# Transformer block: retention plus three-branch attention, output projection, convolutional gated FFN

A Trainium2 kernel in Tile, and a series of changes to it. Each change is traced through the code, then its result is given.

The kernel runs one block over 512 tokens of width 1024, splitting most matmul operands into a float32r high part and a residual. `fetch` streams weights through `pieces` in order: `sync` loads `raw`, ScalarE copies it to `wh`, VectorE or GpSimd subtracts to give `wl`, and `nextw` hands out the pairs by index. Projections go through `chunk`, a generator that accumulates four token blocks in `acc` banks. Attention units alternate `soft` and `out` inside `weave`, which advances the generator `filler` (retention and the first steps of the output projection) between their operations. Tiles share the slots of their tag, and the tracked dependencies, the slot releases and the pacing edges of `pe.note` order the engines.

## The inputs

The reference program's inputs, by name, type and shape:

~~~text
x: float32 [1, 512, 1024]
norm_mix_pre: float32 [1, 1024]
w_in: float32 [1, 1024, 2840]
ret_gn_w: float32 [1, 512]
cmp_k_pos: float32 [1, 32, 64]
cmp_k_w1: float32 [1, 2048, 256]
cmp_k_w2: float32 [1, 256, 64]
cmp_v_pos: float32 [1, 32, 64]
cmp_v_w1: float32 [1, 2048, 256]
cmp_v_w2: float32 [1, 256, 64]
w_out: float32 [1, 1024, 1024]
norm_mix_post: float32 [1, 1024]
norm_ffn_pre: float32 [1, 1024]
ffn_w_up: float32 [1, 1024, 5632]
ffn_conv: float32 [1, 3, 5632]
ffn_w_down: float32 [1, 2816, 1024]
norm_ffn_post: float32 [1, 1024]
~~~

## The kernel

This version passes the check below.

~~~python
from contextlib import ExitStack
import numpy as np
import concourse.bacc as bacc
import concourse.bass as bass
import concourse.tile as tile
from concourse import mybir
F32 = mybir.dt.float32
F32R = mybir.dt.float32r
AF = mybir.ActivationFunctionType
ALU = mybir.AluOpType
AX = mybir.AxisListType
P = 128
D = 1024
S = 512
NT = 4
KT = 8
DFF = 2816
NF = DFF // P
NCMP = 31
NEG = -1e30
RH = 4
LOOKAHEAD = 2
TLS = True
SCALE = "ADAA"
ORDER = (0, 1, 2, 3)
QUANTA = (3, 4, 5, 5)
PRE = 6
def _rope_tables(pos, dim):
    inv = 1.0 / (10000.0 ** (np.arange(0, dim, 2, dtype=np.float32) / np.float32(dim)))
    ang = pos.astype(np.float32)[:, None] * inv.astype(np.float32)[None, :]
    c, s = np.cos(ang).astype(np.float32), np.sin(ang).astype(np.float32)
    return np.concatenate([c, c], 1), np.concatenate([-s, s], 1)
class _Pack:
    def __init__(self):
        self.parts, self.off, self.n = [], {}, 0
    def add(self, name, a):
        a = np.ascontiguousarray(a, dtype=np.float32).reshape(P, -1)
        self.off[name] = (self.n, a.shape[1])
        self.parts.append(a)
        self.n += a.shape[1]
    def array(self):
        return np.ascontiguousarray(np.concatenate(self.parts, 1))
def _constants():
    pk = _Pack()
    pk.add("ident", np.eye(P))
    c, s = _rope_tables(np.arange(S), 64)
    pk.add("C", c.reshape(NT, P, 64).transpose(1, 0, 2))
    pk.add("S", s.reshape(NT, P, 64).transpose(1, 0, 2))
    i = np.arange(P)
    tri = np.zeros((P, S))
    tri[:, S - P:] = np.where(i[None, :] <= i[:, None], 0.0, NEG)
    pk.add("mask", tri)
    pk.add("rmask", np.where(i[:, None] <= i[None, :], 1.0, 0.0))
    end = np.arange(32) * 16 + 31
    tok = np.arange(S).reshape(NT, P).T
    ok = end[None, None, :] <= tok[:, :, None]
    pk.add("cadd", np.where(ok, 0.0, NEG))
    pk.add("cmul", np.where(ok, 1.0, 0.0))
    gam = 1.0 - 2.0 ** (-5.0 - np.arange(RH, dtype=np.float64))
    pk.add("ks", gam[None, :] ** (-(i[:, None] + 1.0)) / 8.0)
    xi = gam[None, :] ** (i[:, None] + 1.0)
    pk.add("xi", xi)
    pk.add("xi2", xi * xi)
    pk.add("gC", np.stack([np.repeat(gam[2 * p:2 * p + 2] ** 128.0, 64) for p in range(2)], 1))
    cc, cs = _rope_tables(np.tile(end, 4), 64)
    pk.add("Cc", cc)
    pk.add("Sc", cs)
    return pk
def _layout(inp):
    f = lambda n: np.asarray(inp[n])
    x = f("x")[0]
    d = {"x": np.ascontiguousarray(x)}
    d["xT"] = np.ascontiguousarray(x.T.reshape(4, 2, P, S).transpose(0, 2, 1, 3))
    w = f("w_in")[0]
    o = np.cumsum([0, 256, 256, 512, 512, 512, 128, 128, 128, 128, 128, 128, 24])
    rq, rk, rv, rg, nq, kcm, vcm, ksl, vsl, kwn, vwn, ng = [w[:, o[i]:o[i + 1]] for i in range(12)]
    def kpack(m, n):
        k, c = m.shape
        return np.ascontiguousarray(m.reshape(k // (P * n), n, P, c).transpose(0, 2, 1, 3))
    for name, cols in (("w_rg", [rg]), ("w_k", [ksl, kwn, kcm, vcm]), ("w_v", [vsl, vwn, ng]),
                       ("w_nq", [nq]), ("w_rqk", [rq, rk]), ("w_rv", [rv])):
        d[name] = kpack(np.concatenate(cols, 1), 2)
    for kv in "kv":
        m = f(f"cmp_{kv}_w1")[0].reshape(2, 16, 64, 256).transpose(0, 2, 1, 3).reshape(P, 16, 256)
        d[f"w1{kv}"] = np.ascontiguousarray(m.reshape(P, 4, 4, 256).transpose(1, 0, 2, 3))
    wo = f("w_out")[0]
    ret = wo[:512]
    nsa = wo[512:].reshape(2, 2, 2, 64, D).transpose(0, 2, 1, 3, 4).reshape(512, D)
    wo = np.concatenate([ret, nsa], 0)
    d["wo0"] = kpack(wo[:, :512], 2)
    d["wo1"] = kpack(wo[:, 512:], 2)
    up = f("ffn_w_up")[0].reshape(KT, P, 2, NF, P)
    d["wup"] = np.ascontiguousarray(up.transpose(3, 2, 1, 0, 4))
    d["wdn"] = np.ascontiguousarray(f("ffn_w_down")[0].reshape(NF, P, 1, D))
    d["bcast"] = np.stack([f("norm_mix_post")[0], f("norm_ffn_pre")[0], f("norm_ffn_post")[0]], 0)
    d["gnw"] = np.ascontiguousarray(f("ret_gn_w"))
    sm = _Pack()
    sm.add("nw", f("norm_mix_pre")[0].reshape(KT, P).T)
    pos = np.stack([f(f"cmp_{kv}_pos")[0].reshape(2, 16, 64).transpose(0, 2, 1).reshape(P, 16) for kv in "kv"], 1)
    sm.add("pos", pos)
    sm.add("cw", f("ffn_conv")[0].reshape(3, 2 * NF, P).transpose(2, 1, 0))
    for kv in "kv":
        sm.add(f"w2{kv}", f(f"cmp_{kv}_w2")[0].reshape(2, P, 64).transpose(1, 0, 2))
    d["small"] = sm.array()
    cn = _constants()
    d["consts"] = cn.array()
    return d, sm.off, cn.off
def _body(ctx, tc, io, out, soff, coff):
    nc = tc.nc
    cp = ctx.enter_context(tc.tile_pool(name="cp", bufs=1))
    st = ctx.enter_context(tc.tile_pool(name="st", bufs=4))
    gp = ctx.enter_context(tc.tile_pool(name="gp", bufs=1))
    pp = ctx.enter_context(tc.tile_pool(name="pp", bufs=1, space=bass.MemoryType.PSUM))
    act, dve, pool, sync = nc.scalar, nc.vector, nc.gpsimd, nc.sync
    class pe:
        anchor = None
        last = None
        @staticmethod
        def note(i):
            if pe.anchor is not None:
                tc.add_manual_dep(i.ins, pe.anchor, mybir.DependencyInfo(
                    mybir.DependencyClass.NoSync, mybir.DependencyReason.DATA), reason="pace")
                pe.anchor = None
            pe.last = i.ins.name
            return i
        @staticmethod
        def matmul(*a, **k):
            return pe.note(nc.tensor.matmul(*a, **k))
        @staticmethod
        def transpose(*a, **k):
            return pe.note(nc.tensor.transpose(*a, **k))
    cnt = [0]
    def nm(s):
        cnt[0] += 1
        return f"{s}_{cnt[0]}"
    def s4(shape, dt=F32, n="s"):
        return gp.tile(shape, dt, name=nm(n), tag="s4", bufs=18)
    def k8(shape, dt=F32, n="k"):
        return gp.tile(shape, dt, name=nm(n), tag="k8", bufs=5)
    def s2(shape, dt=F32, n="t"):
        return gp.tile(shape, dt, name=nm(n), tag="s2", bufs=10)
    def pt(shape, n="P"):
        return gp.tile(shape, F32, name=nm(n), tag="P", bufs=10)
    def tiny(shape, n="y"):
        return gp.tile(shape, F32, name=nm(n), tag="tiny", bufs=16)
    def acc(n="acc"):
        return pp.tile([P, 512], F32, name=nm(n), tag="acc", bufs=4)
    def mps(n="m"):
        return pp.tile([P, 512], F32, name=nm(n), tag="m", bufs=3)
    def copy(o, i, scale=None):
        if scale is None:
            act.activation(o, i, AF.Copy)
        else:
            act.activation(o, i, AF.Copy, scale=scale)
    def f(ap):
        return ap.bitcast(F32)
    pieces = []
    for nme in ("w_k", "w_v"):
        pieces += [(io[nme][j], (2, io[nme].shape[3])) for j in range(4)]
    for j in range(4):
        pieces += [(io["w_nq"][j], (2, 512)), (io["w1k"][j], (4, 256)), (io["w1v"][j], (4, 256))]
    for nme in ("w_rqk", "w_rv", "w_rg", "wo0", "wo1"):
        pieces += [(io[nme][j], (2, 512)) for j in range(4)]
    nwo = len(pieces)
    wide = set(range(nwo - 4, nwo)) | {nwo + 3}
    pieces += [(io["wup"][i, gv], (KT, P)) for i in range(NF) for gv in range(2)]
    pieces += [(io["wdn"][k], (1, D)) for k in range(NF)]
    ready = []
    taken = [0]
    def lo_pool(i):
        return 24 <= i < 32
    def fetch():
        i = len(ready)
        if i >= len(pieces):
            return
        src, (a, b) = pieces[i]
        raw = st.tile([P, a, b], F32, name=nm("raw"), tag="raw", bufs=2)
        parts = [slice(q, q + 1) for q in range(a)] if i == 0 else [slice(0, a)]
        for q in parts:
            sync.dma_start(raw[:, q], src[:, q])
        if i in wide:
            both = k8([P, 2, a, b], F32R, "wb")
            wh, wl = both[:, 0], both[:, 1]
        else:
            wh = st.tile([P, a, b], F32R, name=nm("wh"), tag="wh", bufs=3)
            wl = st.tile([P, a, b], F32R, name=nm("wl"), tag="wl", bufs=3)
        eng = pool if lo_pool(i) else dve
        for q in parts:
            copy(wh[:, q], raw[:, q])
            eng.tensor_tensor(wl[:, q], raw[:, q], f(wh[:, q]), op=ALU.subtract)
        ready.append((wh, wl))
    def nextw():
        i = taken[0]
        taken[0] += 1
        while len(ready) < min(i + 1 + LOOKAHEAD, len(pieces)):
            fetch()
        return ready[i]
    sm = cp.tile([P, io["small"].shape[1]], F32, name="sm")
    act.dma_start(sm, io["small"])
    xh, xl = [], []
    nw0 = soff["nw"][0]
    for j in range(4):
        raw = s4([P, 2, S], n="xraw")
        for a in range(2):
            sync.dma_start(raw[:, a, :], io["xT"][j, :, a, :])
        h, l = s4([P, 2, S], F32R, "xh"), s4([P, 2, S], F32R, "xl")
        for a in range(2):
            sc = sm[:, nw0 + 2 * j + a:nw0 + 2 * j + a + 1]
            copy(h[:, a, :], raw[:, a, :], scale=sc)
            dve.scalar_tensor_tensor(l[:, a, :], raw[:, a, :], sc, f(h[:, a, :]), op0=ALU.mult, op1=ALU.subtract)
        xh.append(h)
        xl.append(l)
        if len(ready) < 4:
            fetch()
    cn = cp.tile([P, io["consts"].shape[1]], F32, name="cn")
    sync.dma_start(cn, io["consts"])
    def C(name):
        o, n = coff[name]
        return cn[:, o:o + n]
    def M(name):
        o, n = soff[name]
        return sm[:, o:o + n]
    ident = C("ident")
    mhalf = cp.tile([P, 8], F32, name="mhalf")
    pool.memset(mhalf, -0.5)
    ropeC = C("C").rearrange("p (t d) -> p t d", t=NT)
    ropeS = C("S").rearrange("p (t d) -> p t d", t=NT)
    gnw = cp.tile([P, 512], F32, name="gnw")
    sync.dma_start(gnw, io["gnw"].to_broadcast([P, 512]))
    def rsqrt(o, var, n):
        pool.tensor_tensor(o, var, mhalf[:, :n], op=ALU.pow)
    ss = cp.tile([P, 4], F32, name="ss")
    rstd = cp.tile([P, 4], F32, name="rstd")
    nrstd = cp.tile([P, 4], F32, name="nrstd")
    hrstd = cp.tile([P, 4], F32, name="hrstd")
    ksr = cp.tile([P, 4, RH], F32, name="ksr")
    def input_norm():
        for t in range(NT):
            raw = s4([P, D], n="xnat")
            sync.dma_start(raw, io["x"][t * P:(t + 1) * P, :])
            act.activation(raw, raw, AF.Square, accum_out=ss[:, t:t + 1])
        dve.tensor_scalar(ss, ss, 1.0 / D, 1e-6, op0=ALU.mult, op1=ALU.add)
        rsqrt(rstd, ss, 4)
        dve.tensor_scalar(nrstd, rstd, -1.0, None, op0=ALU.mult)
        dve.tensor_scalar(hrstd, rstd, 0.5, None, op0=ALU.mult)
        dve.tensor_tensor(ksr, rstd.unsqueeze(2).to_broadcast([P, 4, RH]),
                          C("ks").unsqueeze(1).to_broadcast([P, 4, RH]), op=ALU.mult)
    def mm3(o, ah, al, bh, bl, start, stop):
        pe.matmul(o, ah, bh, start=start, stop=False)
        pe.matmul(o, ah, bl, start=False, stop=False)
        pe.matmul(o, al, bh, start=False, stop=stop)
    def chunk(lh, ll, ncols, evac, fine=8, tail=1):
        n = 0
        accs = [acc() for _ in range(NT)]
        for j in range(5 - tail):
            if j < 4 - tail:
                W = {j: nextw()}
                order = [(j, a, t) for a in range(2) for t in range(NT)]
            else:
                W = {q: nextw() for q in range(j, 4)}
                order = [(q, a, t) for t in range(NT) for q in range(j, 4) for a in range(2)]
            for j, a, t in order:
                wh, wl = W[j]
                ts = slice(t * P, (t + 1) * P)
                mm3(accs[t][:, :ncols], lh[j][:, a, ts], ll[j][:, a, ts], wh[:, a, :], wl[:, a, :],
                    j == 0 and a == 0, j == 3 and a == 1)
                n += 1
                if n % fine == 0 and n < 32:
                    yield
                if j == 3 and a == 1:
                    evac(t, accs[t])
        yield
    def rope(o, xr, nh, t, outdup=False, split=None, eng=dve):
        ct = ropeC[:, t, :].unsqueeze(1)
        st_ = ropeS[:, t, :].unsqueeze(1)
        a = s2([P, nh, 64], n="ra")
        b = s2([P, nh, 64], n="rb")
        eng.tensor_tensor(a, xr, ct.to_broadcast([P, nh, 64]), op=ALU.mult)
        eng.tensor_tensor(b[:, :, 0:32], xr[:, :, 32:64], st_[:, :, 0:32].to_broadcast([P, nh, 32]), op=ALU.mult)
        eng.tensor_tensor(b[:, :, 32:64], xr[:, :, 0:32], st_[:, :, 32:64].to_broadcast([P, nh, 32]), op=ALU.mult)
        if outdup:
            eng.tensor_tensor(o, a.unsqueeze(2).to_broadcast([P, nh, 2, 64]),
                              b.unsqueeze(2).to_broadcast([P, nh, 2, 64]), op=ALU.add)
        elif split:
            for i, o in enumerate(split):
                eng.tensor_tensor(o.rearrange("p (h d) -> p h d", h=4), a[:, 4 * i:4 * i + 4, :],
                                  b[:, 4 * i:4 * i + 4, :], op=ALU.add)
        else:
            eng.tensor_tensor(o, a, b, op=ALU.add)
    def transpose4(src):
        m = mps("tp").rearrange("p (a b) -> p a b", a=4)
        for q in range(4):
            pe.transpose(m[:, q, :], src(q), ident)
        return m
    G = []
    def ev_rg(t, a):
        g = G[0][:, t, :]
        th = s2([P, 512], n="th")
        act.activation(th, a, AF.Tanh, scale=hrstd[:, t:t + 1])
        copy(g, a, scale=hrstd[:, t:t + 1])
        dve.scalar_tensor_tensor(g, th, 1.0, g, op0=ALU.add, op1=ALU.mult)
        pool.tensor_tensor(g, g, gnw, op=ALU.mult)
    KH, KL = k8([P, 4, S], F32R, "KH"), k8([P, 4, S], F32R, "KL")
    TC = [k8([P, 16, 2, 2, 32], F32R, "Tc") for _ in range(2)]
    for kv in range(2):
        pool.memset(f(TC[kv][64:128, :, :, :, 31:32]), 0.0)
    pos = M("pos").rearrange("p (a j) -> p a j", a=2)
    def ev_k(t, a):
        ts = slice(t * P, (t + 1) * P)
        xr = s2([P, 4, 64], n="xr")
        copy(xr, a[:, 0:256].rearrange("p (h d) -> p h d", h=4), scale=rstd[:, t:t + 1])
        kcd = s2([P, 4, 2, 64], n="kcd")
        copy(kcd, a[:, 256:512].rearrange("p (h d) -> p h d", h=4).unsqueeze(2).to_broadcast([P, 4, 2, 64]),
             scale=rstd[:, t:t + 1])
        kd = s2([P, 4, 2, 64], n="kd")
        rope(kd, xr, 4, t, outdup=True)
        m = transpose4(lambda q: kd[:, q, :, :].rearrange("p a d -> p (a d)"))
        copy(KH[:, :, ts], m)
        dve.tensor_tensor(KL[:, :, ts], m, f(KH[:, :, ts]), op=ALU.subtract)
        m = transpose4(lambda q: kcd[:, q, :, :].rearrange("p a d -> p (a d)"))
        U = s2([P, 4, 8, 16], n="U")
        mv = m.rearrange("p (kv g) (n j) -> p kv (g n) j", kv=2, j=16)
        Uv = U.rearrange("p (kv g) n j -> p kv (g n) j", kv=2)
        for kv in range(2):
            dve.tensor_tensor(Uv[:, kv], mv[:, kv], pos[:, kv, :].unsqueeze(1).to_broadcast([P, 16, 16]), op=ALU.add)
        for kv in range(2):
            for half in range(2):
                n0, u0 = 8 * t - half, 0
                if n0 < 0:
                    n0, u0 = 0, 1
                n1 = 8 * t + 8 - half
                r = slice(64 * half, 64 * half + 64)
                src = U[r, 2 * kv:2 * kv + 2, u0:8, :]
                hi = TC[kv][r, :, 0, :, n0:n1].rearrange("p j g n -> p g n j")
                lo = TC[kv][r, :, 1, :, n0:n1].rearrange("p j g n -> p g n j")
                copy(hi, src)
                dve.tensor_tensor(lo, src, f(hi), op=ALU.subtract)
    VV = [s4([P, 2, 4, 2, 64], F32R, "VV") for _ in range(2)]
    igates = cp.tile([P, NT, 3, 8], F32, name="igates")
    def ev_v(t, a):
        av = a[:, 0:256].rearrange("p (h d) -> p h d", h=4)
        v = VV[t // 2][:, t % 2]
        copy(v[:, :, 0, :], av, scale=rstd[:, t:t + 1])
        dve.scalar_tensor_tensor(v[:, :, 1, :], av, rstd[:, t:t + 1], f(v[:, :, 0, :]), op0=ALU.mult, op1=ALU.subtract)
        g = igates[:, t].rearrange("p a b -> p (a b)")
        act.activation(g, a[:, 256:280], AF.Exp, scale=nrstd[:, t:t + 1])
        dve.tensor_scalar(g, g, 1.0, None, op0=ALU.add)
    TQ = [s4([P, 4, 2, P], F32R, "TQ") for _ in range(NT)]
    def ev_nq(t, a):
        xr = s2([P, 8, 64], n="xr")
        copy(xr, a.rearrange("p (h d) -> p h d", h=8), scale=rstd[:, t:t + 1])
        qn = s2([P, 8, 64], n="qn")
        rope(qn, xr, 8, t)
        m = transpose4(lambda q: qn[:, 2 * q:2 * q + 2, :].rearrange("p a d -> p (a d)"))
        for e in range(2):
            r = slice(64 * e, 64 * e + 64)
            z = slice(64 - 64 * e, 128 - 64 * e)
            copy(TQ[t][r, :, e, :], m[r])
            dve.tensor_tensor(TQ[t][z, :, e, :], m[r], f(TQ[t][r, :, e, :]), op=ALU.subtract)
    KC = cp.tile([P, 2, 64], F32R, name="KC")
    VC = cp.tile([P, 2, 4, 2, 64], F32R, name="VC")
    pool.memset(f(VC), 0.0)
    cacc = []
    def compress_mm(kv, j4):
        if not cacc:
            cacc.extend([pp.tile([P, 512], F32, name=nm("cacc"), tag="pv", bufs=1), mps("cacc")])
        a = cacc[kv]
        wh, wl = nextw()
        for jj in range(4):
            j = 4 * j4 + jj
            lhs = TC[kv][:, j].rearrange("p a g n -> p (a g n)")
            pe.matmul(a[:, :256], lhs, wh[:, jj, :], start=j == 0, stop=False)
            pe.matmul(a[:, :256], lhs, wl[:, jj, :], start=False, stop=j == 15)
    def compress(kv):
        a = cacc[kv]
        tmp = s2([64, 256], n="ctmp")
        copy(tmp, a[64:128, :256])
        hid = s2([64, 256], n="hid")
        dve.tensor_tensor(hid, a[0:64, :256], tmp, op=ALU.add)
        act.activation(hid, hid, AF.Gelu_apprx_tanh)
        m = mps("hT")
        for hc in range(2):
            pe.transpose(m[:, hc * 64:hc * 64 + 64], hid[:, hc * P:(hc + 1) * P], ident[:64, :64])
        w2 = M("w2k" if kv == 0 else "w2v").rearrange("p (a d) -> p a d", a=2)
        if kv == 0:
            hT = s2([P, 2, 64], n="hidT")
            dve.tensor_copy(hT.rearrange("p a n -> p (a n)"), m[:, :128])
            o = mps("kc")
            for hc in range(2):
                pe.matmul(o[0:64, 0:64], hT[:, hc, :], w2[:, hc, :], start=hc == 0, stop=hc == 1)
            ra, rb = s2([64, 64], n="ra"), s2([64, 64], n="rb")
            cc, cs = C("Cc"), C("Sc")
            dve.tensor_tensor(ra, o[0:64, 0:64], cc[0:64], op=ALU.mult)
            dve.tensor_tensor(rb[:, 0:32], o[0:64, 32:64], cs[0:64, 0:32], op=ALU.mult)
            dve.tensor_tensor(rb[:, 32:64], o[0:64, 0:32], cs[0:64, 32:64], op=ALU.mult)
            kd = s2([64, 2, 64], n="kcdup")
            dve.tensor_tensor(kd, ra.unsqueeze(1).to_broadcast([64, 2, 64]),
                              rb.unsqueeze(1).to_broadcast([64, 2, 64]), op=ALU.add)
            m2 = mps("kcT")
            pe.transpose(m2[:, 0:64], kd.rearrange("p a d -> p (a d)"), ident[:64, :64])
            copy(KC[:, 0, :], m2[:, 0:64])
            dve.tensor_tensor(KC[:, 1, :], m2[:, 0:64], f(KC[:, 0, :]), op=ALU.subtract)
        else:
            hT = s2([P, 2, 2, 4, 32], n="hidT")
            for hc in range(2):
                src = m[:, hc * 64:hc * 64 + 64].rearrange("p (g n) -> p g n", g=2)
                dve.tensor_copy(hT[:, hc], src.unsqueeze(2).to_broadcast([P, 2, 4, 32]))
            o = mps("vc")
            for g in range(2):
                for hc in range(2):
                    pe.matmul(o[:, g * 64:g * 64 + 64], hT[:, hc, g].rearrange("p a n -> p (a n)"), w2[:, hc, :],
                              start=hc == 0, stop=hc == 1)
            ov = o[:, 0:128].rearrange("p (g d) -> p g d", g=2)
            for h in range(4):
                r = slice(32 * h, 32 * h + 32)
                copy(VC[r, :, h, 0, :], ov[r])
                dve.tensor_tensor(VC[r, :, h, 1, :], ov[r], f(VC[r, :, h, 0, :]), op=ALU.subtract)
    y32 = [s4([P, 2, S], n="y32") for _ in range(2)]
    cadd = C("cadd").rearrange("p (t n) -> p t n", t=NT)
    cmul = C("cmul").rearrange("p (t n) -> p t n", t=NT)
    mask = C("mask")
    class Unit:
        def __init__(self, g, qb):
            self.g, self.qb, self.N = g, qb, P * (qb + 1)
            self.qts = [TQ[qb][:, 2 * g + h // 2, h % 2, :] for h in range(4)]
            self.sums, self.rr, self.nmx = tiny([P, 12], "sums"), tiny([P, 12], "rr"), tiny([P, 8], "nmx")
            self.gt = igates[:, qb, :, 4 * g:4 * g + 4]
            self.Ps, self.pv = [None, None], None
        def gate(self, b):
            s = slice(4 * b, 4 * b + 4)
            r = self.rr[:, s]
            dve.scalar_tensor_tensor(r, self.sums[:, s], 1e-30, self.gt[:, b, :], op0=ALU.max, op1=ALU.mult)
            dve.reciprocal(r, r)
        def soft(self, b):
            N, Ps = self.N, []
            self.Ps[b] = Ps
            n = max(1, 512 // N) if N <= 256 else 1
            def score(h0):
                m = mps("s")[:, :n * N].rearrange("p (h k) -> p h k", h=n)
                pg = pt([P, n, N], n="P")
                for i in range(n):
                    pe.matmul(m[:, i, :], self.qts[h0 + i], KH[:, 2 * b + self.g, :N], start=True, stop=False)
                    pe.matmul(m[:, i, :], self.qts[h0 + i], KL[:, 2 * b + self.g, :N], start=False, stop=True)
                for i in range(n):
                    c = 4 * b + h0 + i
                    dve.tensor_tensor_reduce(pg[:, i, :], m[:, i, :], mask[:, S - N:], scale=-0.125, scalar=3e38,
                                             op0=ALU.add, op1=ALU.min, accum_out=self.nmx[:, c:c + 1])
                    act.activation(pg[:, i, :], pg[:, i, :], AF.Exp, bias=self.nmx[:, c:c + 1], scale=-1.0,
                                   accum_out=self.sums[:, 4 + c:5 + c])
                    Ps.append(pg[:, i, :])
                if h0 + n == 4:
                    self.gate(b + 1)
                    for i in range(4):
                        sc = self.rr[:, 4 * (b + 1) + i:4 * (b + 1) + i + 1]
                        if SCALE[i] == "A":
                            copy(Ps[i], Ps[i], scale=sc)
                        else:
                            dve.tensor_scalar(Ps[i], Ps[i], sc, None, op0=ALU.mult)
            return [lambda h=h: score(h) for h in range(0, 4, n)]
        def out(self, b):
            if self.pv is None:
                self.pv = pp.tile([P, 512], F32, name=nm("pv"), tag="pv", bufs=1)
            Ps, parts = self.Ps[b], {}
            def trans(kb):
                m = transpose4(lambda h: Ps[h][:, kb * P:(kb + 1) * P])
                ph, pl = s2([P, 4, P], F32R, "ph"), s2([P, 4, P], F32R, "pl")
                copy(ph, m)
                dve.tensor_tensor(pl, m, f(ph), op=ALU.subtract)
                parts[kb] = ph, pl
            def pvmm(kb):
                ph, pl = parts[kb]
                v = VV[kb // 2][:, kb % 2, 2 * b + self.g].rearrange("p a d -> p (a d)")
                last = b == 1 and kb == self.qb
                pe.matmul(self.pv, v, ph.rearrange("p a b -> p (a b)"), start=b == 0 and kb == 0, stop=False)
                pe.matmul(self.pv, v, pl.rearrange("p a b -> p (a b)"), start=False, stop=last)
            seq = []
            for kb in range(self.qb + 1):
                seq.append(lambda kb=kb: trans(kb))
                if kb > 0:
                    seq.append(lambda kb=kb: pvmm(kb - 1))
            seq.append(lambda: pvmm(self.qb))
            return seq
        def csoft(self):
            g, qb = self.g, self.qb
            m = mps("cs").rearrange("p (h n) -> p h n", n=32)
            for h in range(4):
                pe.matmul(m[:, h, :], self.qts[h], KC[:, 0, 32 * g:32 * g + 32], start=True, stop=False)
                pe.matmul(m[:, h, :], self.qts[h], KC[:, 1, 32 * g:32 * g + 32], start=False, stop=True)
            e = gp.tile([P, 4, 32], F32, name=nm("ce"), tag="ce", bufs=2)
            mx = tiny([P, 4], "cmx")
            dve.tensor_tensor(e, m[:, 0:4, :], cadd[:, qb, :].unsqueeze(1).to_broadcast([P, 4, 32]), op=ALU.add)
            dve.tensor_reduce(mx, e, axis=AX.X, op=ALU.max)
            dve.tensor_tensor(e, e, mx.unsqueeze(2).to_broadcast([P, 4, 32]), op=ALU.subtract)
            act.activation(e, e, AF.Exp, scale=0.125)
            dve.tensor_tensor(e, e, cmul[:, qb, :].unsqueeze(1).to_broadcast([P, 4, 32]), op=ALU.mult)
            dve.tensor_reduce(self.sums[:, 0:4], e, axis=AX.X, op=ALU.add)
            self.gate(0)
            dve.tensor_tensor(e, e, self.rr[:, 0:4].unsqueeze(2).to_broadcast([P, 4, 32]), op=ALU.mult)
            self.e = e
        def cout(self):
            m = mps("ct")
            pe.transpose(m[:, 0:P], self.e.rearrange("p h n -> p (h n)"), ident)
            ch = gp.tile([P, P], F32R, name=nm("ch"), tag="ch", bufs=2)
            cl = gp.tile([P, P], F32R, name=nm("cl"), tag="ch", bufs=2)
            copy(ch, m[:, 0:P])
            dve.tensor_tensor(cl, m[:, 0:P], f(ch), op=ALU.subtract)
            for h in range(4):
                vc = VC[:, self.g, h].rearrange("p a d -> p (a d)")
                for c in (ch, cl):
                    pe.matmul(self.pv[:, h * P:(h + 1) * P], vc, c, start=False, stop=False)
        def finish(self):
            g, ts = self.g, slice(self.qb * P, self.qb * P + P)
            lo = s2([64, 512], n="pvl")
            copy(lo, self.pv[64:128, :])
            for q in range(2):
                dve.tensor_tensor(y32[g][64 * q:64 * q + 64, :, ts],
                                  self.pv[0:64, 256 * q:256 * q + 256].rearrange("p (a b) -> p a b", a=2),
                                  lo[:, 256 * q:256 * q + 256].rearrange("p (a b) -> p a b", a=2), op=ALU.add)
            y_nsa(g, self.qb)
    RN, RQ, RK, RV, rets, yns, rdefer = [], [], [], [], [], [], []
    def ret_alloc():
        RQ.append(s4([P, NT, 2, P], n="RQ"))
        RK.append(k8([P, NT, 2, 2, P], n="RK"))
        pool.memset(RK[0][0:64, :, :, 1, :], 0.0)
        pool.memset(RK[0][64:128, :, :, 0, :], 0.0)
        RV.append(k8([P, NT, 512], n="RV"))
        RN.append(s4([P, NT, 256], n="RN"))
        G.append(k8([P, NT, 512], n="G"))
    def ev_rqk(t, a):
        xr = s2([P, 8, 64], n="xr")
        copy(xr[:, 0:4, :], a[:, 0:256].rearrange("p (h d) -> p h d", h=4), scale=rstd[:, t:t + 1])
        dve.tensor_tensor(xr[:, 4:8, :], a[:, 256:512].rearrange("p (h d) -> p h d", h=4),
                          ksr[:, t, :].unsqueeze(2).to_broadcast([P, 4, 64]), op=ALU.mult)
        kn, qn = RN[0][:, t, :], s2([P, 256], n="rqn")
        rope(xr, xr, 8, t, split=(qn, kn), eng=pool)
        def later():
            m = transpose4(lambda q: (qn, kn)[q // 2][:, (q % 2) * P:(q % 2 + 1) * P])
            copy(RQ[0][:, t], m[:, 0:2, :])
            for q in range(2):
                r = slice(64 * q, 64 * q + 64)
                copy(RK[0][r, t, :, q, :], m[r, 2:4, :])
        rdefer.append(later)
    def ev_rv(t, a):
        copy(RV[0][:, t, :], a, scale=rstd[:, t:t + 1])
    yh, yl = [], []
    def y_alloc():
        for _ in range(4):
            yh.append(s4([P, 2, S], F32R, "yh"))
            yl.append(s4([P, 2, S], F32R, "yl"))
    ST = cp.tile([P, 2, 2, P], F32, name="ST")
    pool.memset(ST, 0.0)
    gC = C("gC")
    def ret_a(t):
        rq, rk, rv = RQ[0][:, t], RK[0][:, t], RV[0][:, t, :]
        m = mps("rs").rearrange("p (h i) -> p h i", h=4)
        for h in range(4):
            pe.matmul(m[:, h, :], rk[:, h // 2, h % 2, :], rq[:, h // 2, :], start=True, stop=True)
        yield
        sT = s2([P, 4, P], n="sT")
        dve.tensor_tensor(sT, m, C("rmask").unsqueeze(1).to_broadcast([P, 4, P]), op=ALU.mult)
        yield
        o = acc("ro").rearrange("p (h e) -> p h e", h=4)
        for h in range(4):
            pe.matmul(o[:, h, :], sT[:, h, :], rv[:, h * P:(h + 1) * P], start=True, stop=t == 0)
            if t > 0:
                pe.matmul(o[:, h, :], rq[:, h // 2, :], ST[:, h // 2, h % 2, :], start=False, stop=True)
        if t < 3:
            kvp = mps("kv").rearrange("p (a b e) -> p a b e", a=2, b=2)
            for p in range(2):
                pe.matmul(kvp[:, p].rearrange("p b e -> p (b e)"), RN[0][:, t, p * P:(p + 1) * P],
                          rv[:, 256 * p:256 * p + 256], start=True, stop=True)
            for q in range(2):
                r = slice(64 * q, 64 * q + 64)
                if t > 0:
                    dve.tensor_tensor(ST[r, :, q, :], kvp[r, :, q, :], ST[r, :, q, :], op=ALU.add)
                else:
                    dve.tensor_copy(ST[r, :, q, :], kvp[r, :, q, :])
            for p in range(2):
                dve.tensor_scalar(ST[:, p], ST[:, p], gC[:, p:p + 1], None, op0=ALU.mult)
        bs, mv = tiny([P, 4, 6], "bs"), tiny([P, 4, 2], "mv")
        for h in range(4):
            dve.bn_stats(bs[:, h, :], o[:, h, :])
            dve.bn_aggr(mv[:, h, :], bs[:, h, :])
        rs = tiny([P, 4], "rs")
        dve.tensor_tensor(rs, mv[:, :, 1], C("xi2"), op=ALU.mult)
        dve.tensor_scalar(rs, rs, 1e-5, None, op0=ALU.add)
        rsqrt(rs, rs, 4)
        pool.tensor_tensor(rs, rs, C("xi"), op=ALU.mult)
        gv = G[0][:, t, :].rearrange("p (h e) -> p h e", h=4)
        pool.tensor_tensor(gv, gv, rs.unsqueeze(2).to_broadcast([P, 4, P]), op=ALU.mult)
        rets.append((o, mv, gv))
    def ret_n(t):
        o, mv, gv = rets[t]
        yn = s2([P, 4, P], n="yn")
        yns.append(yn)
        for h in range(4):
            dve.scalar_tensor_tensor(yn[:, h, :], o[:, h, :], mv[:, h, 0:1], gv[:, h, :], op0=ALU.subtract,
                                     op1=ALU.mult)
    def ret_b(t):
        ts = slice(t * P, (t + 1) * P)
        m = transpose4(lambda q: yns[t][:, q, :])
        for p in range(2):
            copy(yh[p][:, :, ts], m[:, 2 * p:2 * p + 2, :])
            dve.tensor_tensor(yl[p][:, :, ts], m[:, 2 * p:2 * p + 2, :], f(yh[p][:, :, ts]), op=ALU.subtract)
    early = []
    def y_nsa(g, qb):
        if not yh:
            early.append((g, qb))
            return
        ts = slice(qb * P, qb * P + P)
        copy(yh[2 + g][:, :, ts], y32[g][:, :, ts])
        dve.tensor_tensor(yl[2 + g][:, :, ts], y32[g][:, :, ts], f(yh[2 + g][:, :, ts]), op=ALU.subtract)
    def run(gen):
        for _ in gen:
            pass
    g0 = chunk(xh, xl, 512, ev_k)
    next(g0)
    input_norm()
    run(g0)
    run(chunk(xh, xl, 280, ev_v))
    gn = chunk(xh, xl, 512, ev_nq)
    for j4 in range(4):
        next(gn)
        compress_mm(0, j4)
        compress_mm(1, j4)
    run(gn)
    ret_alloc()
    mix = []
    sm2 = cp.tile([P, NT, 2], F32, name="sm2")
    junk = cp.tile([P, 512], mybir.dt.bfloat16, name="junk")
    def ev_wo0(t, a):
        mix.append(s4([P, D], n="mix"))
        copy(mix[t][:, 0:512], a)
        act.activation(junk, a, AF.Square, accum_out=sm2[:, t, 0:1])
    def filler():
        yield from chunk(xh, xl, 512, ev_rqk, fine=2)
        for i, _ in enumerate(chunk(xh, xl, 512, ev_rv, fine=2)):
            if rdefer and i % 2 == 1:
                rdefer.pop(0)()
            yield
        yield from chunk(xh, xl, 512, ev_rg, fine=2)
        y_alloc()
        for u in early:
            y_nsa(*u)
        for i in range(NT + 2):
            if 0 <= i - 2:
                ret_b(i - 2)
            if 0 <= i - 1 < NT:
                ret_n(i - 1)
            if i < NT:
                yield from ret_a(i)
            yield
        for _ in range(8):
            next(wo0)
            yield
    fl, wo0 = filler(), chunk(yh, yl, 512, ev_wo0, fine=2, tail=2)
    def weave(seq, n):
        done = 0
        for i, op in enumerate(seq):
            op()
            mark = pe.last
            while done < n * (i + 1) // len(seq):
                pe.anchor = mark
                next(fl, None)
                pe.anchor = None
                done += 1
    def step(cur, prev):
        u, b = cur if cur else (None, 0)
        seq = list(u.soft(b)) if u else []
        if b == 1:
            seq.append(u.csoft)
        if prev is not None:
            w, c = prev
            o = w.out(c)
            if c == 1:
                o.insert(min(2, len(o) - 1), w.cout)
                o.append(w.finish)
            seq += o
        weave(seq, QUANTA[u.qb if u else 3])
    if True:
        for _ in range(PRE):
            next(fl)
        compress(0)
        compress(1)
        prev = None
        for qb in ORDER:
            for g in range(2):
                u = Unit(g, qb)
                for b in range(2):
                    step((u, b), prev)
                    prev = (u, b)
        step(None, prev)
        run(fl)
        run(wo0)
    wpost = s4([P, D], n="wpost")
    sync.dma_start(wpost, io["bcast"][0:1, :].to_broadcast([P, D]))
    wpre = s4([P, D], n="wpre")
    sync.dma_start(wpre, io["bcast"][1:2, :].to_broadcast([P, D]))
    w1p = [nextw() for _ in range(4)]
    h2h = [s4([P, 2, S], F32R, "h2h") for _ in range(4)]
    h2l = [s4([P, 2, S], F32R, "h2l") for _ in range(4)]
    x2 = []
    hns = [None] * NT
    def wo1(t):
        ts = slice(t * P, (t + 1) * P)
        a = acc("wo1")
        for j in range(4):
            for b in range(2):
                mm3(a, yh[j][:, b, ts], yl[j][:, b, ts], w1p[j][0][:, b, :], w1p[j][1][:, b, :],
                    j == 0 and b == 0, j == 3 and b == 1)
        act.activation(junk, a, AF.Square, accum_out=sm2[:, t, 1:2])
        r = tiny([P, 4], "r1")
        dve.tensor_tensor(r[:, 0:1], sm2[:, t, 0:1], sm2[:, t, 1:2], op=ALU.add)
        dve.tensor_scalar(r[:, 0:1], r[:, 0:1], 1.0 / D, 1e-6, op0=ALU.mult, op1=ALU.add)
        rsqrt(r[:, 1:2], r[:, 0:1], 1)
        xr = s4([P, D], n="xres")
        sync.dma_start(xr, io["x"][ts, :])
        x2.append(mix[t])
        m0, m1 = mix[t][:, 0:512], mix[t][:, 512:1024]
        dve.scalar_tensor_tensor(m0, m0, r[:, 1:2], wpost[:, 0:512], op0=ALU.mult, op1=ALU.mult)
        dve.scalar_tensor_tensor(m1, a, r[:, 1:2], wpost[:, 512:1024], op0=ALU.mult, op1=ALU.mult)
        dve.tensor_tensor(mix[t], mix[t], xr, op=ALU.add)
        act.activation(xr, mix[t], AF.Square, accum_out=r[:, 2:3])
        dve.tensor_scalar(r[:, 2:3], r[:, 2:3], 1.0 / D, 1e-6, op0=ALU.mult, op1=ALU.add)
        rsqrt(r[:, 3:4], r[:, 2:3], 1)
        dve.scalar_tensor_tensor(xr, mix[t], r[:, 3:4], wpre, op0=ALU.mult, op1=ALU.mult)
        hns[t] = xr
    def h2(t):
        ts = slice(t * P, (t + 1) * P)
        for q in range(2):
            m = transpose4(lambda k: hns[t][:, (4 * q + k) * P:(4 * q + k + 1) * P])
            for p in range(2):
                j = 2 * q + p
                copy(h2h[j][:, :, ts], m[:, 2 * p:2 * p + 2, :])
                dve.tensor_tensor(h2l[j][:, :, ts], m[:, 2 * p:2 * p + 2, :], f(h2h[j][:, :, ts]), op=ALU.subtract)
    cw = M("cw").rearrange("p (c w) -> p c w", w=3)
    acts = [k8([P, 4, S], n="act") for _ in range(5)]
    acts.append(s4([P, 2, S], n="act"))
    def up(a, w, c0, c1):
        wh, wl = w
        for k in range(KT):
            bh, bl = h2h[k // 2][:, k % 2, c0:c1], h2l[k // 2][:, k % 2, c0:c1]
            pe.matmul(a[:, c0:c1], wh[:, k, :], bh, start=k == 0, stop=False)
            pe.matmul(a[:, c0:c1], wh[:, k, :], bl, start=False, stop=False)
            pe.matmul(a[:, c0:c1], wl[:, k, :], bh, start=False, stop=k == KT - 1)
    def conv(a, i):
        v = s2([P, S], n="v")
        copy(v, a, scale=cw[:, i, 2:3])
        dve.scalar_tensor_tensor(v[:, 1:], a[:, :S - 1], cw[:, i, 1:2], v[:, 1:], op0=ALU.mult, op1=ALU.add)
        dve.scalar_tensor_tensor(v[:, 2:], a[:, :S - 2], cw[:, i, 0:1], v[:, 2:], op0=ALU.mult, op1=ALU.add)
        return v
    def glu(i, ag, av):
        g = conv(ag, i)
        act.activation(g, g, AF.Gelu_apprx_tanh)
        v = conv(av, NF + i)
        dve.tensor_tensor(acts[i // 4][:, i % 4, :], g, v, op=ALU.mult)
    wo1(0)
    wo1(1)
    wo1(2)
    h2(0)
    wo1(3)
    h2(1)
    ws = [nextw() for _ in range(4)]
    ab = [acc("up") for _ in range(4)]
    for c0 in (0, 256):
        for i in range(4):
            up(ab[i], ws[i], c0, c0 + 256)
            if c0 == 0 and i in (1, 3):
                h2(2 + i // 2)
    glu(0, ab[0], ab[1])
    glu(1, ab[2], ab[3])
    for i in range(2, NF):
        ag, av = acc("ug"), acc("uv")
        up(ag, nextw(), 0, S)
        up(av, nextw(), 0, S)
        glu(i, ag, av)
    wfin = s4([P, D], n="wfin")
    sync.dma_start(wfin, io["bcast"][2:3, :].to_broadcast([P, D]))
    dacc = [[acc("d"), acc("d")] for t in range(2)]
    dacc += [[mps("d"), mps("d")], [mps("d"), pp.tile([P, 512], F32, name=nm("d"), tag="pv", bufs=1)]]
    TAIL = 4
    def split_act(k):
        src = acts[k // 4][:, k % 4, :]
        ah, al = s2([P, S], F32R, "ah"), s2([P, S], F32R, "al")
        copy(ah, src)
        dve.tensor_tensor(al, src, f(ah), op=ALU.subtract)
        return ah, al
    def down(t, k, A, W):
        ts = slice(t * P, (t + 1) * P)
        (ah, al), (wh, wl) = A, W
        for c in range(2):
            cs = slice(c * 512, c * 512 + 512)
            mm3(dacc[t][c], ah[:, ts], al[:, ts], wh[:, 0, cs], wl[:, 0, cs], k == 0, k == NF - 1)
    for k in range(NF - TAIL):
        W = nextw()
        A = split_act(k)
        for t in range(NT):
            down(t, k, A, W)
    tail = []
    for k in range(NF - TAIL, NF):
        tail.append((split_act(k), nextw()))
    for t in range(NT):
        ts = slice(t * P, (t + 1) * P)
        for c in range(2):
            cs = slice(c * 512, c * 512 + 512)
            for q in range(TAIL):
                (ah, al), (wh, wl) = tail[q]
                mm3(dacc[t][c], ah[:, ts], al[:, ts], wh[:, 0, cs], wl[:, 0, cs], False, q == TAIL - 1)
        s = tiny([P, 4], "fs")
        for c in range(2):
            act.activation(junk, dacc[t][c], AF.Square, accum_out=s[:, c:c + 1])
        dve.tensor_tensor(s[:, 2:3], s[:, 0:1], s[:, 1:2], op=ALU.add)
        dve.tensor_scalar(s[:, 2:3], s[:, 2:3], 1.0 / D, 1e-6, op0=ALU.mult, op1=ALU.add)
        rsqrt(s[:, 3:4], s[:, 2:3], 1)
        for c in range(2):
            cs = slice(c * 512, c * 512 + 512)
            o = s2([P, 512], n="o")
            dve.scalar_tensor_tensor(o, dacc[t][c], s[:, 3:4], wfin[:, cs], op0=ALU.mult, op1=ALU.mult)
            dve.tensor_tensor(o, o, x2[t][:, cs], op=ALU.add)
            sync.dma_start(out[ts, cs], o)
def kernel(**inputs):
    from concourse.bass_utils import run_bass_kernel_spmd
    arrays, soff, coff = _layout(inputs)
    nc = bacc.Bacc("TRN2", target_bir_lowering=False, num_devices=1)
    io = {k: nc.dram_tensor(k, v.shape, F32, kind="ExternalInput").ap() for k, v in arrays.items()}
    out = nc.dram_tensor("out_0_dram", (S, D), F32, kind="ExternalOutput").ap()
    with tile.TileContext(nc, schedule_with_timeline_sim=TLS) as tc, ExitStack() as ctx:
        _body(ctx, tc, io, out, soff, coff)
    r = run_bass_kernel_spmd(nc, [arrays], core_ids=[0])
    return r.results[0]["out_0_dram"].reshape(1, S, D)
~~~

## The check

Each version is built for the chip and then run in the instruction-level simulator with its race detector on. The run must end, and the outputs must be finite and agree with the reference within bounds. A version can fail by a data race (a PSUM bank conflict among them), a semaphore race, a deadlock, NaN or inf, wrong values, a read of memory that it has not written, or a refusal by the build. The simulator fills memory that was never written with NaN and refuses most reads of bytes that still belong to an earlier tile. Tile gives a tile its slot at its first write; tiles of one tag take their slots in the order in which the code first writes them, while other ready work may be reordered; a deadlock over slots is found when the kernel is built.

## Change 1, to the kernel above

~~~diff
--- before.py
+++ after.py
@@ -20,10 +20,10 @@
 NEG = -1e30
 RH = 4
 LOOKAHEAD = 2
-TLS = True
+TLS = False
 SCALE = "ADAA"
 ORDER = (0, 1, 2, 3)
-QUANTA = (3, 4, 5, 5)
+QUANTA = (2, 3, 4, 5)
 PRE = 6
 def _rope_tables(pos, dim):
     inv = 1.0 / (10000.0 ** (np.arange(0, dim, 2, dtype=np.float32) / np.float32(dim)))
@@ -138,9 +138,9 @@
     def k8(shape, dt=F32, n="k"):
         return gp.tile(shape, dt, name=nm(n), tag="k8", bufs=5)
     def s2(shape, dt=F32, n="t"):
-        return gp.tile(shape, dt, name=nm(n), tag="s2", bufs=10)
+        return gp.tile(shape, dt, name=nm(n), tag="s2", bufs=9)
     def pt(shape, n="P"):
-        return gp.tile(shape, F32, name=nm(n), tag="P", bufs=10)
+        return gp.tile(shape, F32, name=nm(n), tag="P", bufs=8)
     def tiny(shape, n="y"):
         return gp.tile(shape, F32, name=nm(n), tag="tiny", bufs=16)
     def acc(n="acc"):
@@ -155,7 +155,7 @@
     def f(ap):
         return ap.bitcast(F32)
     pieces = []
-    for nme in ("w_k", "w_v"):
+    for nme in ("w_rg", "w_k", "w_v"):
         pieces += [(io[nme][j], (2, io[nme].shape[3])) for j in range(4)]
     for j in range(4):
         pieces += [(io["w_nq"][j], (2, 512)), (io["w1k"][j], (4, 256)), (io["w1v"][j], (4, 256))]
~~~

The change turns TLS off, lowers QUANTA, cuts the s2 and P rings to 9 and 8 buffers, and places w_rg ahead of w_k and w_v in pieces. Two things are to be checked: whether the P tiles live across a step's soft and out fit in 8 slots, and whether the order of pieces matches the order in which chunk and compress_mm call nextw().

At N = 384 and 512 `soft` has n = 1 and takes four tiles from `pt`; at N = 128 and 256 it takes one and two. `step` lists the current `soft` ahead of the previous step's `out`, so at most four new tiles and four awaiting `trans` are live. Before the next `soft`, the older four have had their last `transpose4`. Eight slots suffice.

`pieces` now begins with four `w_rg` entries of 512 columns, then four of `w_k` with 512, then four of `w_v` with 128 + 128 + 24 = 280. `nextw` hands them out by `taken[0]`. `chunk(xh, xl, 512, ev_k)` draws indices 0 to 3, which are `w_rg`: the wrong weights, but 512 wide, so the shapes agree.

`run(chunk(xh, xl, 280, ev_v))` then draws index 4, the first `w_k` piece. Its first `mm3` pairs the output `accs[t][:, :ncols]`, 280 columns, with `wh[:, a, :]`, 512 columns. The product lhsT.T @ rhs has as many columns as rhs, so the build refuses this matmul while the code is being traced.

Verdict: the build refuses it.

Result: the version was refused by the build.

~~~text
AssertionError: matmul output free dimension mismatch: expected 512 (rhs free dimension), but got 280
  line 614, in run: for _ in gen:
  line 265, in chunk: mm3(accs[t][:, :ncols], lh[j][:, a, ts], ll[j][:, a, ts], wh[:, a, :], wl[:, a, :],
  line 249, in mm3: pe.matmul(o, ah, bh, start=start, stop=False)
  line 128, in matmul: return pe.note(nc.tensor.matmul(*a, **k))
~~~

## Change 2, to the kernel above

~~~diff
--- before.py
+++ after.py
@@ -650,10 +650,8 @@
             if i < NT:
                 yield from ret_a(i)
             yield
-        for _ in range(8):
-            next(wo0)
-            yield
-    fl, wo0 = filler(), chunk(yh, yl, 512, ev_wo0, fine=2, tail=2)
+        yield from chunk(yh, yl, 512, ev_wo0, fine=2, tail=2)
+    fl = filler()
     def weave(seq, n):
         done = 0
         for i, op in enumerate(seq):
@@ -690,8 +688,8 @@
                     step((u, b), prev)
                     prev = (u, b)
         step(None, prev)
-        run(fl)
-        run(wo0)
+        for _ in fl:
+            pass
     wpost = s4([P, D], n="wpost")
     sync.dma_start(wpost, io["bcast"][0:1, :].to_broadcast([P, D]))
     wpre = s4([P, D], n="wpre")
~~~

The change makes the first-half output projection, with ev_wo0, the last stage of filler, so weave may advance all of it, where before only eight steps were taken there. Two things are to be checked: whether every yh[2 + g] and yl[2 + g] slice is written by y_nsa before the chunk's matmuls read it, and whether the mix tiles find free s4 slots at their first writes.

`y_nsa(g, qb)` is called last in `finish`. Unit (1, 3) finishes in `step(None, prev)`, whose ten ops are four `trans`, four `pvmm`, `cout` and `finish`. `filler` yields 3 · 16 + 14 = 62 times before the new chunk, which adds 16. It is advanced 6 + 4 · (3 + 4 + 5 + 5) = 74 times before that step and five times in it, after ops 2, 4, 6, 8 and 10.

With `tail=2`, advances 63 to 70 read `yh[0]` and `yh[1]`; 71 to 78 take each t with q = 2, then q = 3. Advance 78, after op 8, reads `yh[3]` at columns 384:512, two ops ahead of the `finish` that writes them. No earlier write exists to wait for, so the matmul reads what a dead tile (`xh`, `xl`, `TQ[0]` or `TQ[1]`) left in that slot. A chip would multiply the same stale bytes.

When `mix` is first written, in code order `yh`/`yl` (8), `VV` (2) and `y32[1]` are live; four more make 15 of 18.

Verdict: it reads memory that it has not written, or goes out of bounds.

Result: the version read memory that it had not written, or went out of bounds.

~~~text
RuntimeError: Attempt to read data for sbuf tensor yh_418_2114 (id: 334) accessed memory that's potentially conflicting with
  - xh_2_72 (line 137, 
~~~

## Change 3, to the kernel above

~~~diff
--- before.py
+++ after.py
@@ -20,7 +20,7 @@
 NEG = -1e30
 RH = 4
 LOOKAHEAD = 2
-TLS = True
+TLS = False
 SCALE = "ADAA"
 ORDER = (0, 1, 2, 3)
 QUANTA = (3, 4, 5, 5)
~~~

The change sets TLS to False, so TileContext schedules the same traced code with schedule_with_timeline_sim off. Two things are to be checked: whether the s4, k8, s2 and PSUM rings can always free a slot for the next first write in code order, and whether the edges that pe.note adds from pe.anchor agree with the data dependencies and form no cycle.

`s4` is tightest at `h2(0)`: eight `yh`/`yl`, four `mix`, `wpost`, `wpre` and three `xres` tiles hold 17 of 18 slots, and `h2(0)` first writes eight more. The last readers of `yh` and `yl` are the matmuls of `wo1(3)`. They need an `acc` bank and the weights in `w1p`, no `s4` slot, so they can pass the blocked copies and free eight. Nine slots then cover `h2h`, `h2l` and the last `xres`. `k8` holds `KH`, `KL`, `RK`, `RV`, `G`, five of five, because both `TC` tiles are dead at `ret_alloc`. `s2` peaks at eight tail halves plus two `o`, ten. `dacc` takes four `acc`, three `m` and one `pv`, the eight PSUM banks.

`weave` sets `pe.anchor` to `mark`, a PE instruction already traced, and `pe.note` orders the next traced one behind it. Data dependencies also run from earlier code to later, so the edges close no cycle. `pe.anchor` is `None` again before `wo1`, so no pacing edge pins `wo1(3)`. Any schedule that honours these edges computes the same values.

Verdict: it passes the check.

Result: the version passed the check.
